# A change to a kernel

A Trainium2 kernel in raw Bass. Each change is traced through the code before it is run; then its result is given, and at the end why.

## The inputs

From the reference program:

~~~python
D_MODEL = 1024
BATCH = 1
SEQ = 256
DEPTH = 2
CHUNK = 64
N_A = DEPTH // 2
N_B = DEPTH - N_A
N_DENSE = (DEPTH + 1) // 2
N_MOE = DEPTH // 2
GMLP_CHUNK = 128
A_FFN = 6 * D_MODEL
A_HALF = A_FFN // 2
A_GROUPS = 8
A_GROUP_DIM = A_HALF // A_GROUPS
B_HEAD_DIM = 64
B_HEADS = D_MODEL // B_HEAD_DIM
Q_BLOCK = 128
D_FF = ((8 * D_MODEL // 3 + 255) // 256) * 256
N_EXPERTS = 8
TOP_K = 2
D_EXPERT = 7 * D_MODEL // 2
RMS_EPS = 1e-6
NEG_INF = -1e30
HEAD_DIM = 64
ROT_DIM = HEAD_DIM // 4
ROPE_THETA = 500000.0
DIL_GROUPS = ((128, 1), (512, 4), (2048, 16))
HEADS_PER_DIL_GROUP = 2
N_HEADS_A = len(DIL_GROUPS) * HEADS_PER_DIL_GROUP
N_HEADS_B = 6
N_HEADS_M = 4
MOBA_BLOCK = 256
MOBA_TOPK = 3
MOBA_Q_CHUNK = 32
N_MEM = 256
D_FF_2 = 4 * D_MODEL
N_BRANCH = 3
WIDTH_A = N_HEADS_A * HEAD_DIM
WIDTH_A_OUT = HEADS_PER_DIL_GROUP * HEAD_DIM
WIDTH_B = N_HEADS_B * HEAD_DIM
WIDTH_M = N_HEADS_M * HEAD_DIM
D_IN = 3 * WIDTH_A + 3 * WIDTH_B + WIDTH_M + N_BRANCH * D_MODEL
def setup_inputs(seed=0):
    out = dict(first_inputs(seed))
    for name, value in second_inputs(seed + 1).items():
        if name != "x":
            out[name + "_2"] = value
    return out
def setup_inputs(seed=0):
    import zlib
    import numpy as np
    out = dict(_drawn_inputs(seed))
    spreads = {}
    factors = {'a_v_norm_g': 3.173,
     'kv_norm_g': 8.0,
     'kv_b_f': 3.658,
     'k_norm_g': 3.925,
     'b_norm_g': 4.478,
     'q_norm_g': 8.0,
     'norm_mix_2': 3.945,
     'norm_mem_2': 8.0}
    for name, (base, spread) in spreads.items():
        noise = np.random.default_rng([zlib.crc32(name.encode()), seed]).standard_normal(out[name].shape)
        drawn = base * np.exp(spread * noise) if base else spread * noise
        out[name] = jnp.asarray(drawn.astype(out[name].dtype))
    for name, factor in factors.items():
        out[name] = (out[name] * factor).astype(out[name].dtype)
    return out
~~~

## The kernel

This version passes the check below. Parts that the changes do not touch are left out, as marked.

~~~python
from contextlib import ExitStack
import concourse.bass as bass
from concourse import mybir
F32 = mybir.dt.float32
F32R = mybir.dt.float32r
BF16 = mybir.dt.bfloat16
I32 = mybir.dt.int32
U32 = mybir.dt.uint32
ALU = mybir.AluOpType
ACT = mybir.ActivationFunctionType
AX = mybir.AxisListType
P = 128
S = 256
NT = S // P
D = 1024
KC = D // P
BANK = 512
EPS = 1e-6
DEPTH = 2
HD = 64
# ... lines 21 to 23 left out
NA = A_HALF // BANK
D_FF = 2816
NF = D_FF // 256
HEADS = D // HD
N_EXP = 8
D_EXP = 3584
NS = D_EXP // BANK
SLOTS = P
D_FF2 = 4096
NU = D_FF2 // BANK
W_A, W_B, W_M = 384, 384, 256
NQ = (3 * W_A + 3 * W_B + W_M) // BANK
NG = 3 * D // BANK
H_A, H_B, H_M = 2, 6, 4
ROT = 8
UNIT = 2048
RING = 3
# ... lines 41 to 44 left out
C_SIN = C_COS + NT * ROT
N_CST = C_SIN + NT * ROT
G_A, G_F, G_KV, G_B, G_BT = 0, 8, 16, 24, 32
# ... lines 48 to 53 stand in the diff
    two = lambda *k: [(*k, 0), (*k, 1)]
    for c in range(NA):
        first += two("av", c)
    first += two("au", 0)
    for c in range(1, NA):
        first += two("au", c) + two("ad", c - 1)
    first += two("ad", NA - 1)
    first += two("fu", 0)
    for c in range(1, NF):
        first += two("fu", c) + [("fd", c - 1)]
    first += [("fd", NF - 1)]
    for name, c in QKVG:
        first += two(name, c)
    first += [("bo", i) for i in range(4)]
# ... lines 68 to 75 stand in the diff
        layer += two("mu", c) + two("md", c - 1)
    layer += two("md", NU - 1)
    return first, layer
FIRST, LAYER = unit_numbers()
N_FIRST, N_LAYER = len(FIRST), len(LAYER)
UNITS = {k: n for n, k in enumerate(FIRST)}
UNITS.update({k: N_FIRST + n for n, k in enumerate(LAYER)})
# ... lines 83 to 92 left out
T_LAYER = ([("nX", g) for g in range(4)] + [("nMem", g) for g in range(4)]
           + [("qT2", g) for g in range(4)] + [("kT2", g) for g in range(4)]
           + [("oT2", g) for g in range(3)] + [("yT", g) for g in range(4)] + [("nU", g) for g in range(4)]
# ... lines 96 to 99 left out
def number_fills():
    last = [None, None]
    for where, keys in (("first", T_FIRST), ("layer", T_LAYER)):
        if where == "layer":
            last = [None, None]
        for n, k in enumerate(keys):
            bank = k[-1] % 2
            T_NUM[k] = n + (len(T_FIRST) if where == "layer" else 0)
# ... lines 108 to 111 left out
H_FIRST = [k for k in T_FIRST if k[0] not in NOT_SPLIT]
H_LAYER = [k for k in T_LAYER if k[0] not in NOT_SPLIT]
# ... lines 114 to 120 stand in the diff
NORMS = {k: n for n, k in enumerate(["A", "V", "F", "KV", "K", "Q", "M", "X", "Mem", "U"])}
LATE = {k: n for n, k in enumerate(["A", "F", "KV", "M", "X", "Mem", "U"])}
# ... lines 123 to 134 left out
def items_first():
    out = []
    for t in range(NT):
        n = 8 // (t + 1)
        for h0 in range(0, HEADS, n):
# ... lines 140 to 142 left out
def items_layer():
    out = []
    for t in range(NT):
# ... lines 146 to 158 left out
        else:
            out += [(t, a[0:1]), (t, a[1:2]), (t, b[0:3]), (t, b[3:6])]
# ... lines 161 to 166 stand in the diff
            b_w_in, b_w_out, m_w_router, m_w_in, m_w_out, w_in_2, w_proj_2, w_out_2, w_mem_kv_2, w_up_2, w_down_2,
            out):
    ctx = ExitStack()
    with ctx:
# ... lines 171 to 175 left out
        w_hi = sb("w_hi", [P, RING, UNIT], F32R)
        w_lo = sb("w_lo", [P, RING, UNIT], F32R)
        h = sb("h", [P, NT, D])
        xr = sb("xr", [P, NT, D])
        x_hi = sb("x_hi", [P, KC, S], F32R)
        x_lo = sb("x_lo", [P, KC, S], F32R)
        t_hi = sb("t_hi", [P, KC, S], F32R)
        t_lo = sb("t_lo", [P, KC, S], F32R)
        gu = sb("gu", [P, NT, BANK])
        pr = sb("pr", [P, NT, BANK])
        arena = sb("arena", [P, 6 * NT * D])
        qz = sb("qz", [P, HEADS, S])
        kT = sb("kT", [P, KC, S])
        cst = sb("cst", [P, N_CST])
        sml = sb("sml", [P, N_SML])
        gcur = sb("gcur", [P, 3 * KC])
        identb = sb("identb", [P, P], BF16)
        maskb = sb("maskb", [P, N_MASK, P], BF16)
        wf = sb("wf", [P, KC, HEADS])
        wr = sb("wr", [P, KC, N_EXP])
        wr2 = sb("wr2", [P, KC, 2 * N_EXP], F32R)
        ss = sb("ss", [P, NT])
        var = sb("var", [P, 2 * HEADS])
        sd = sb("sd", [P, 2 * HEADS])
        rs = sb("rs", [P, 2 * HEADS])
# ... lines 201 to 203 left out
        sums = sb("sums", [P, NT, HEADS])
        rsum = sb("rsum", [P, NT, HEADS])
# ... lines 206 to 225 left out
        sel = slab(5).rearrange("p (h j) -> p h j", h=HEADS)
# ... lines 227 to 245 left out
        gates = slab(1, NT * 16, at=D + 144).rearrange("p (t n) -> p t n", t=NT)
# ... lines 247 to 249 left out
        km = qkv[:, :, NQ * BANK:NQ * BANK + 2 * W_M]
# ... lines 251 to 254 left out
        Y = ctx.enter_context(nc.psum_tensor("Y", [P, 4, BANK], F32))
        U = ctx.enter_context(nc.psum_tensor("U", [P, 2, BANK], F32))
        T = ctx.enter_context(nc.psum_tensor("T", [P, 2, BANK], F32))
# ... lines 258 to 260 left out
        pT_sb = pr[:, :, :].rearrange("p a n -> p (a n)")
        def pair(n):
# ... lines 263 to 269 stand in the diff
        s_wsp = sem("s_wsp")
        s_gv = sem("s_gv")
# ... lines 272 to 280 left out
        lo_ready = sem("lo_ready")
        unit_used = sem("unit_used")
        t_filled = sem("t_filled")
        t_split = sem("t_split")
# ... lines 285 to 291 left out
        proj_out = sem("proj_out")
# ... lines 293 to 310 left out
        o_done = sem("o_done")
        pj_sums = sem("pj_sums")
# ... lines 313 to 341 left out
        def used(key, l=None):
            n = UNITS[key] + 1
            return n if l is None else l * N_LAYER + n
        def filled(key, l=None):
            n = T_NUM[key] + 1
            return n if l is None else l * N_TL + n
        def split(key, l=None):
            n = H_NUM[key] + 1
            return n if l is None else l * N_HL + n
        def proj(key, l=None):
            n = PROJ[key] + 1
            return n if l is None else l * N_PL + n
        def hid(key, l=None):
            n = HID[key] + 1
            return n if l is None else l * NU + n
        def norm_no(key, l=None):
            n = NORMS[key] + 1
            return n if l is None else l * 3 + n
        def xr_no(key, l=None):
            n = XRS[key] + 1
            return n if l is None else l * 3 + n
        def rs_no(key, l=None):
# ... lines 364 to 367 left out
        def sums_no(key, l=None):
# ... lines 369 to 374 left out
        def unit_slot(u):
            return u % RING
# ... lines 377 to 380 left out
        def _(sp):
# ... lines 382 to 410 left out
            for u, key in enumerate(FIRST):
                if u >= RING:
                    sp.wait_ge(lo_ready, u + 1 - RING)
                if key[0] == "fu":
                    both = raw[:, unit_slot(u), :].rearrange("p (kc ab n) -> p ab kc n", kc=4, ab=2)
                    for ab in range(2):
                        sp.dma_start(both[:, ab], f_in[key[1], key[2], ab]).then_inc(loaded[unit_slot(u)], 16)
                    continue
                source = first_src[key[0]](*key[1:])
                sp.dma_start(dst(u, source), source).then_inc(loaded[unit_slot(u)], 16)
# ... lines 421 to 425 left out
            with sp.Fori(0, npass) as ps:
                with sp.Fori(0, N_EXP) as e:
                    base = sp.snap((ps * N_EXP + e) * N_EU)
                    for k, key in enumerate(EXPERT):
                        if k == E_RAW - RING:
                            sp.wait_ge(lo_ready, N_FIRST)
# ... lines 432 to 442 left out
            with sp.Fori(0, DEPTH) as l:
                sp.wait_ge(e_lo, units)
                for key in LAYER:
# ... lines 446 to 449 left out
                    sp.wait_ge(lo_ready, l * N_LAYER + (u + 1 - RING))
                    source = layer_src[key[0]](l, *key[1:])
                    sp.dma_start(dst(u, source), source).then_inc(loaded[unit_slot(u)], 16)
# ... lines 453 to 456 left out
        def _(pool):
# ... lines 458 to 460 left out
            pool.dma_start(wf[:, :, :], kv_w[:, 2 * D:2 * D + HEADS].rearrange("(kc p) n -> p kc n", p=P)).then_inc(s_wf, 16)
# ... lines 462 to 468 left out
        def _(act):
            at = [0]
            def hi(u, l=None):
# ... lines 472 to 474 left out
                if u >= RING:
                    n = u + 1 - RING
                    act.wait_ge(unit_used, n if l is None else l * N_LAYER + n)
                act.activation(w_hi[:, s, :], raw[:, s, :], ACT.Copy).then_inc(hi_ready, 1)
            def ahead(key, l=None):
                end = N_FIRST if l is None else N_FIRST + N_LAYER
                while at[0] < min(UNITS[key] + AHEAD + 1, end):
                    hi(at[0], l)
                    at[0] += 1
# ... lines 484 to 488 left out
            def split_rows(name, dest, gain, l=None, groups=4, start=0):
                for g in range(start, groups):
                    act.wait_ge(t_filled, filled((name, g), l))
                    b = T_BANK[name, g]
                    if gain is None:
                        last = act.activation(dest[:, 2 * g:2 * g + 2, :].rearrange("p k n -> p (k n)"), T[:, b, :], ACT.Copy)
                    else:
                        for i in range(2):
                            kc = 2 * g + i
                            last = act.activation(dest[:, kc, :], T[:, b, i * S:(i + 1) * S], ACT.Copy,
                                                  scale=gain[:, kc:kc + 1])
                    last.then_inc(t_split, 1)
            def gains(c):
                return sml[:, c:c + KC]
            def evac(key, dest, func, banks, norm, l=None):
                ahead((*key, 1), l)
                act.wait_ge(unit_used, used((*key, 1), l))
                for t in range(NT):
                    last = act.activation(dest(t), banks[t], func, scale=late(norm, t))
                last.then_inc(proj_out, 1)
            def hidden(key, func, norm, l=None, width=BANK):
                ahead((*key, 0 if key[1] == 0 else 1), l)
                act.wait_ge(unit_used, used((*key, 1), l))
# ... lines 512 to 524 left out
            def softmax(items, beside, l=None):
                beside(-1)
                for i in range(-1, len(items)):
                    if i >= 0:
                        beside(i)
                        pT_copy(i, l)
                    if i + 1 == len(items):
                        break
                    t, outs = items[i + 1]
                    act.wait_ge(mx_ready, item_no(i + 1, l))
                    at_col = 0
                    for j, (o, tiles) in enumerate(outs):
                        w = len(tiles) * P
                        last = act.activation(p_sb[:, at_col:at_col + w], logit_bank[:, at_col:at_col + w], ACT.Exp,
                                              bias=nmx[:, (i + 1) % 2, j:j + 1], accum_out=sums[:, t, o:o + 1])
                        at_col += w
                    last.then_inc(p_ready, 1)
            def pT_copy(i, l):
                act.wait_ge(p_turned, item_no(i, l))
                act.activation(pT_sb[:, 0:BANK], U[:, 0, :], ACT.Copy).then_inc(pT_a, 1)
# ... lines 545 to 548 left out
            split_rows("nA", x_hi, gains(G_A), start=2)
            ahead(("av", 0, 0))
            root("A", NT)
            for c in range(NA):
                evac(("av", c), lambda t: v_a[:, t, c * BANK:(c + 1) * BANK], ACT.Gelu, pair(c), "A")
# ... lines 554 to 563 left out
            ahead(("ad", NA - 1, 1))
            split_rows("nF", x_hi, gains(G_F))
# ... lines 566 to 569 left out
            ahead(("fd", NF - 1))
            split_rows("nKV", x_hi, gains(G_KV))
            root("KV", NT)
            def evac_part(key, banks):
                name, c = key
                dest = {"kv": (k_t, v_t), "bi": (q_t, gate_t)}[name][c // 2]
                evac(key, lambda t: dest[:, t, c % 2 * BANK:(c % 2 + 1) * BANK],
                     ACT.Sigmoid if name == "bi" and c >= 2 else ACT.Copy, banks, "KV")
            evac_part(QKVG[0], pair(0))
            split_rows("nB", t_hi, gains(G_B))
            evac_part(QKVG[1], pair(1))
            ahead(("bi", 0, 0))
            root("K", 2 * HEADS)
            for n in range(2, 4):
                evac_part(QKVG[n], pair(n))
            ahead(("kv", 2, 0))
            root("Q", 2 * HEADS)
            ahead(("kv", 2, 1))
            act.wait_ge(f_z, 1)
            act.activation(fe[0:HEADS, :], fa[0:HEADS, :], ACT.Exp).then_inc(f_e, 1)
            evac_part(("kv", 2), side)
# ... lines 591 to 600 stand in the diff
            split_rows("nM", x_hi, gains(G_M))
            root("M", NT)
            act.wait_ge(r_diff, 1)
            act.activation(gw[:, :, 1:2], gw[:, :, 0:1], ACT.Exp).then_inc(r_exp, 1)
            act.wait_ge(unit_used, N_FIRST)
            act.sem_inc(e_used, RING)
            def gather_hi(b, n):
                act.wait_ge(e_gath, n)
                act.activation(x_hi[:, 4 * b:4 * b + 4, 0:SLOTS], Y[:, 3 - b, :].rearrange("p (k n) -> p k n", k=4),
                               ACT.Copy).then_inc(e_ghi, 1)
            def output():
                for n in range(2):
                    last = act.activation(ye[:, n * BANK:(n + 1) * BANK], Y[:, n, :], ACT.Copy)
                last.then_inc(e_y, 1)
            npass = act.alloc_register("npass")
            with act.Fori(0, npass) as ps:
                g0 = act.snap(ps * (2 * (N_EXP + 1)))
                with act.Fori(0, N_EXP) as e:
# ... lines 619 to 624 left out
                    def e_hi_next():
                        nonlocal k
                        s = unit_slot(k)
                        act.wait_ge(e_loaded[k % E_RAW], ld + (k // E_RAW + 1) * 16)
                        act.wait_ge(e_used, base + (k + 1))
                        act.activation(w_hi[:, s, :], e_raw(k), ACT.Copy).then_inc(e_hi, 1)
# ... lines 631 to 640 left out
                    for s in range(NS):
# ... lines 642 to 649 left out
                        act.activation(t_hi[:, 4 * (s % 2):4 * (s % 2) + 4, 0:SLOTS],
# ... lines 651 to 657 left out
            with act.Fori(0, DEPTH) as l:
# ... lines 659 to 663 left out
                split_rows("nX", x_hi, gcur[:, 0:KC], l)
                ahead(("in", 0, 0), l)
                root("X", NT, l)
                for c in range(NQ):
                    evac(("in", c), lambda t: qkv[:, t, c * BANK:(c + 1) * BANK], ACT.Copy, pair(c), "X", l)
                    if c == 1:
# ... lines 670 to 676 stand in the diff
                    ahead((*key, hf), l)
                ahead_gate(0)
                evac_gate(0)
                ahead_gate(2)
# ... lines 681 to 690 stand in the diff
                split_rows("nU", x_hi, gcur[:, 2 * KC:3 * KC], l)
                root("U", NT, l)
# ... lines 693 to 695 left out
                ahead(("md", NU - 1, 1), l)
# ... lines 697 to 699 left out
        def _(dve):
# ... lines 701 to 706 left out
            def lo(u, l=None):
                s = unit_slot(u)
                dve.wait_ge(hi_ready, u + 1 if l is None else l * N_LAYER + (u + 1))
                dve.tensor_tensor(w_lo[:, s, :], raw[:, s, :], w_hi[:, s, :].bitcast(F32), ALU.subtract).then_inc(lo_ready, 1)
            def ahead(key, l=None):
                end = N_FIRST if l is None else N_FIRST + N_LAYER
                while at[0] < min(UNITS[key] + AHEAD + 1, end):
                    lo(at[0], l)
                    at[0] += 1
# ... lines 716 to 734 left out
            def split_rows(name, hi_d, lo_d, gain, l=None, groups=4, start=0):
                for g in range(start, groups):
                    dve.wait_ge(t_split, split((name, g), l))
                    b = T_BANK[name, g]
                    if gain is None:
                        sl = slice(2 * g, 2 * g + 2)
                        last = dve.tensor_tensor(lo_d[:, sl, :].rearrange("p k n -> p (k n)"), T[:, b, :],
                                                 hi_d[:, sl, :].rearrange("p k n -> p (k n)").bitcast(F32), ALU.subtract)
                    else:
                        for i in range(2):
                            kc = 2 * g + i
                            last = dve.scalar_tensor_tensor(lo_d[:, kc, :], T[:, b, i * S:(i + 1) * S], gain[:, kc:kc + 1],
                                                            hi_d[:, kc, :].bitcast(F32), ALU.mult, ALU.subtract)
                    last.then_inc(t_done, 1)
# ... lines 749 to 766 left out
            def add_residual(key, l=None):
# ... lines 768 to 770 left out
                dve.wait_ge(unit_used, used(key, l))
# ... lines 772 to 779 left out
            def softmax(items, beside, finish, l=None):
                for i in range(-1, len(items)):
                    if i >= 0:
                        n = sum(len(o[1]) for o in items[i][1]) * P
                        dve.wait_ge(p_turned, item_no(i, l))
                        dve.tensor_copy(pT_sb[:, BANK:n], U[:, 1, 0:n - BANK]).then_inc(pT_v, 1)
                    if i + 1 < len(items):
                        outs = items[i + 1][1]
                        w = len(outs[0][1]) * P
                        dve.wait_ge(l_filled, item_no(i + 1, l))
                        dve.tensor_reduce(nmx[:, (i + 1) % 2, 0:len(outs)],
                                          logit_bank[:, 0:len(outs) * w].rearrange("p (o w) -> p o w", w=w),
                                          AX.X, ALU.max, negate=True).then_inc(mx_ready, 1)
                    beside(i)
                    if i >= 0 and (i + 1 == len(items) or items[i + 1][0] != items[i][0]):
                        dve.wait_ge(pv_done, item_no(i, l))
                        finish(items[i][0])
            def over_sums(t, n):
                order(dve.reciprocal(rsum[:, t, 0:n], sums[:, t, 0:n]))
                return dve.tensor_tensor(xr[:, t, 0:n * HD].rearrange("p (o d) -> p o d", d=HD),
                                         o_bank[:, 0:n * HD].rearrange("p (o d) -> p o d", d=HD),
                                         rsum[:, t, 0:n].unsqueeze(2).to_broadcast([P, n, HD]), ALU.mult)
# ... lines 802 to 813 left out
            for c in range(NA):
# ... lines 815 to 822 left out
                dve.wait_ge(proj_out, proj(("av", c)))
# ... lines 824 to 876 left out
            def head_norm(rows, key, after):
# ... lines 878 to 885 left out
                for t in range(NT):
                    r3 = rows[:, t, :].rearrange("p (o d) -> p o d", d=HD)
                    last = dve.tensor_tensor(r3, r3, rs[:, t * HEADS:(t + 1) * HEADS].unsqueeze(2).to_broadcast([P, HEADS, HD]),
                                             ALU.mult)
                last.then_inc(v_ready, 1)
            ahead(("kv", 0, 1))
            split_rows("nB", t_hi, t_lo, gains(G_B))
            ahead(("kv", 1, 1))
            dve.wait_ge(proj_out, proj(("kv", 1)))
            head_norm(k_t, "K", ("bi", 0, 0))
            ahead(("bi", 1, 1))
            dve.wait_ge(proj_out, proj(("bi", 1)))
# ... lines 898 to 900 left out
            order(dve.tensor_copy(fe[0:HEADS, :], T[0:HEADS, 0, S:2 * S]))
            dve.tensor_tensor(fz[0:HEADS, :], T[0:HEADS, 0, 0:S], fe[0:HEADS, :], ALU.mult).then_inc(t_done, 1)
            dve.wait_ge(t_done, filled(("fT", 0)))
            order(dve.tensor_scalar(fz[0:HEADS, :], fz[0:HEADS, :], sml[0:HEADS, G_BF:G_BF + 1], None, ALU.add))
            order(dve.tensor_scalar(fe[0:HEADS, :], fz[0:HEADS, :], -1.0, None, ALU.mult))
            dve.tensor_tensor(fa[0:HEADS, :], fe[0:HEADS, :], fz[0:HEADS, :], ALU.min).then_inc(f_z, 1)
            ahead(("kv", 2, 1))
            dve.wait_ge(f_e, 1)
            dve.tensor_scalar(fa[0:HEADS, :], fe[0:HEADS, :], 1.0, None, ALU.add).then_inc(f_z, 1)
# ... lines 910 to 914 left out
            order(dve.scalar_tensor_tensor(fa[0:HEADS, :], fz[0:HEADS, :], 0.0, fe[0:HEADS, :], ALU.min, ALU.subtract))
            dve.tensor_tensor_scan(ncum[0:HEADS, :], ones2[0:HEADS, :], fa[0:HEADS, :], 0.0, ALU.mult, ALU.subtract).then_inc(ncum_ready, 1)
            ahead(("kv", 3, 0))
            dve.wait_ge(s_zero, 1)
            for g in range(4):
                dve.wait_ge(t_filled, filled(("qT", g)))
                for half in range(2):
                    r = slice(half * HD, (half + 1) * HD)
# ... lines 923 to 925 left out
                last.then_inc(t_done, 1)
            ahead(("kv", 3, 1))
# ... lines 928 to 941 stand in the diff
            split_rows("oT", x_hi, x_lo, None)
            add_residual(("bo", 3))
            after_h(3)
            split_rows("nM", x_hi, x_lo, gains(G_M))
# ... lines 946 to 979 left out
            order(dve.memset(gates, 0.0))
            dve.memset(place, -1.0)
            dve.memset(comb, 0.0).then_inc(e_comb, 1)
            order(dve.tensor_tensor(gates[:, :, 0:N_EXP], gate1, gate2, ALU.add))
# ... lines 984 to 997 left out
            def gather_lo(b, n):
                dve.wait_ge(e_ghi, n)
                dve.tensor_tensor(x_lo[:, 4 * b:4 * b + 4, 0:SLOTS], Y[:, 3 - b, :].rearrange("p (k n) -> p k n", k=4),
                                  x_hi[:, 4 * b:4 * b + 4, 0:SLOTS].bitcast(F32), ALU.subtract).then_inc(e_glo, 1)
            def put_back(j, n, banks):
                dve.wait_ge(e_scat, n)
                hs = h[:, j // 2, j % 2 * BANK:(j % 2 + 1) * BANK]
                dve.tensor_tensor(hs, hs, banks[j], ALU.add).then_inc(e_add, 1)
            in_loop = [Y[:, 2, :], Y[:, 3, :], Y[:, 2, :], Y[:, 3, :]]
            with dve.Fori(0, npass) as ps:
                dispatch(0)
                with dve.Fori(0, N_EXP) as e:
# ... lines 1010 to 1014 left out
                    def e_lo_next():
# ... lines 1016 to 1018 left out
                        dve.tensor_tensor(w_lo[:, s, :], e_raw(k), w_hi[:, s, :].bitcast(F32), ALU.subtract).then_inc(e_lo, 1)
# ... lines 1020 to 1027 left out
                    for s in range(NS):
# ... lines 1029 to 1035 left out
                        dve.tensor_tensor(t_lo[:, sl, 0:SLOTS], T[:, s % 2, :].rearrange("p (k n) -> p k n", k=4),
                                          t_hi[:, sl, 0:SLOTS].bitcast(F32), ALU.subtract).then_inc(e_tlo, 1)
# ... lines 1038 to 1048 left out
            with dve.Fori(0, DEPTH) as l:
                at[0] = N_FIRST
                steps[0], steps[1] = 0, dve.snap(l * V_STEPS_LAYER + first_steps)
                dve.tensor_copy(gcur[:, :], sml[:, bass.ds(l * (3 * KC) + G_L, 3 * KC)]).then_inc(g_cur, 1)
# ... lines 1053 to 1055 left out
                dve.wait_ge(unit_used, l * N_LAYER + N_FIRST)
# ... lines 1057 to 1061 left out
                split_rows("nX", x_hi, x_lo, gcur[:, 0:KC], l)
                ahead(("in", 0, 0), l)
                row_scale(h, "X", l)
                ahead(("in", 1, 1), l)
                split_rows("nMem", t_hi, t_lo, gcur[:, KC:2 * KC], l)
                dve.wait_ge(s_mem, l * 16 + 16)
                row_scale(memr, "Mem", l)
                ahead(("mk", 0, 1), l)
                dve.wait_ge(proj_out, proj(("in", NQ - 1), l))
# ... lines 1071 to 1085 left out
                def ahead_gate(b):
                    key, hf = gate_unit(b)
                    ahead((*key, hf), l)
                ahead_gate(0)
                for g in range(4):
                    dve.wait_ge(t_filled, filled(("qT2", g), l))
                    for half in range(2):
                        r = slice(half * HD, (half + 1) * HD)
# ... lines 1094 to 1097 left out
                ahead_gate(1)
                for g in range(4):
                    dve.wait_ge(t_filled, filled(("kT2", g), l))
                    dve.tensor_copy(kT[:, 2 * g:2 * g + 2, :].rearrange("p k n -> p (k n)"),
                                    T[:, T_BANK["kT2", g], :]).then_inc(t_done, 1)
# ... lines 1103 to 1113 stand in the diff
                        last = dve.tensor_tensor(gs, gs, src(t, n), ALU.mult)
                    return last
# ... lines 1116 to 1126 stand in the diff
                dve.wait_ge(branch, l * 4 + 2)
                for t in range(NT):
                    last = dve.tensor_tensor(xr[:, t, :], gat[:, t, 0:D], gat[:, t, 2 * D:3 * D], ALU.add)
# ... lines 1130 to 1136 stand in the diff
                    dve.wait_ge(branch, l * 4 + 3 + t)
                    dve.tensor_tensor(xr[:, t, :], xr[:, t, :], gat[:, t, D:2 * D], ALU.add).then_inc(xr_ready, 1)
                ahead(("pj", 1), l)
                split_rows("yT", x_hi, x_lo, None, l)
                ahead(("pj", 2), l)
                add_residual(("wo", 3), l)
                after_h(l * 2 + 5)
                split_rows("nU", x_hi, x_lo, gcur[:, 2 * KC:3 * KC], l)
# ... lines 1145 to 1148 left out
                ahead(("md", NU - 1, 1), l)
# ... lines 1150 to 1153 left out
            dve.wait_ge(unit_used, N_FIRST + DEPTH * N_LAYER)
# ... lines 1155 to 1168 left out
        def _(pe):
            def products(acc, a_hi, a_lo, b_hi, b_lo, first, last):
                pe.matmul(acc, a_hi, b_hi, start=first, stop=False)
# ... lines 1172 to 1189 stand in the diff
            def beside_unit(key, hf, first, a_hi, a_lo, l=None):
# ... lines 1191 to 1196 stand in the diff
                pe.wait_ge(lo_ready, used(key, l))
                for t in range(NT):
                    for q in range(2):
                        for n in range(2):
                            w = slice(q * D + n * BANK, q * D + (n + 1) * BANK)
                            tok = slice(t * P, (t + 1) * P)
                            last = products(Y[:, 2 * t + n, :], a_hi[:, q, tok], a_lo[:, q, tok], w_hi[:, s, w], w_lo[:, s, w],
# ... lines 1204 to 1206 left out
                last.then_inc(unit_used, 1)
# ... lines 1208 to 1212 left out
            def turn_rows(name, rows, l=None, groups=4):
                for g in range(groups):
# ... lines 1215 to 1230 left out
            def project(key, n, a_hi, a_lo, l=None, fresh=None):
                if n >= 2:
                    pe.wait_ge(proj_out, proj(key, l) - 2)
                up(key, pair(n), a_hi, a_lo, l, fresh)
# ... lines 1235 to 1265 left out
            def softmax(items, value, beside, l=None):
                def logits(i):
                    if i >= 1:
                        pe.wait_ge(p_ready, item_no(i - 1, l))
                    c = 0
                    for o, tiles in items[i][1]:
                        for head, kp, kt, v, mask, forget in tiles:
                            dst = logit_bank[:, c:c + P]
                            q = qz[:, head, items[i][0] * P:(items[i][0] + 1) * P]
                            keys = slice(kt * P, (kt + 1) * P)
                            last = pe.matmul(dst, q, kT[:, kp, keys], start=True, stop=forget is None and mask is None)
                            if forget is not None:
                                last = pe.matmul(dst, sel[:, forget, :], ncum[:, keys], start=False, stop=mask is None)
                            if mask is not None:
                                last = pe.matmul(dst, identb[:, :], maskb[:, mask, :], start=False, stop=True)
                            c += P
                    last.then_inc(l_filled, 1)
                logits(0)
                beside(-1)
                for i in range(len(items)):
                    t, outs = items[i]
                    pe.wait_ge(p_ready, item_no(i, l))
                    n = sum(len(tiles) for _, tiles in outs)
                    for j in range(n):
                        last = pe.transpose(U[:, j // 4, j % 4 * P:(j % 4 + 1) * P], p_sb[:, j * P:(j + 1) * P], ident)
                    last.then_inc(p_turned, 1)
                    if i + 1 < len(items):
                        logits(i + 1)
                    beside(i)
                    pe.wait_ge(pT_a, item_no(i, l))
                    pe.wait_ge(pT_v, item_no(i, l))
                    if i >= 1 and items[i - 1][0] != t:
                        pe.wait_ge(o_done, o_no(t - 1, l))
                    j = 0
                    for o, tiles in outs:
                        for m, tile in enumerate(tiles):
                            last = pe.matmul(o_bank[:, o * HD:(o + 1) * HD], pT_sb[:, j * P:(j + 1) * P], value(tile),
                                             start=m == 0, stop=m == len(tiles) - 1)
                            j += 1
                    last.then_inc(pv_done, 1)
# ... lines 1306 to 1317 left out
            pe.wait_ge(proj_out, proj(("av", NA - 1)))
# ... lines 1319 to 1324 left out
            for n in range(4):
                project(QKVG[n], n, *((x_hi, x_lo) if QKVG[n][0] == "kv" else (t_hi, t_lo)), fresh={0: "nKV", 2: "nB"}.get(n))
# ... lines 1327 to 1330 left out
            for n, part in enumerate((x_hi, x_lo)):
                for kc in range(KC):
                    last = pe.matmul(bank[0:HEADS, 0:S], wf[:, kc, :], part[:, kc, :].bitcast(F32),
                                     start=n == 0 and kc == 0, stop=n == 1 and kc == KC - 1)
            pe.wait_ge(f_diag, 1)
            for t in range(NT):
                last = pe.matmul(bank[0:HEADS, S + t * P:S + (t + 1) * P], ones[:, 0:HEADS], diag[:, t, :], start=True, stop=True)
# ... lines 1338 to 1346 left out
            for hf in range(2):
                beside_unit(("kv", 2), hf, True, x_hi, x_lo)
            pe.wait_ge(v_ready, NT + 1)
            turn_heads("kT", k_t)
            beside_unit(("kv", 3), 0, False, x_hi, x_lo)
            pe.wait_ge(v_ready, NT + 2)
            turn_heads("qT", q_t)
            beside_unit(("kv", 3), 1, False, x_hi, x_lo)
            pe.wait_ge(t_done, filled(("qT", 3)))
            pe.wait_ge(proj_out, proj(("bi", 1)))
# ... lines 1357 to 1364 stand in the diff
            pe.wait_ge(t_done, filled(("oT", 3)))
            for i in range(4):
                down(("bo", i), x_hi[:, 2 * i:2 * i + 2, :], x_lo[:, 2 * i:2 * i + 2, :], i == 0, i == 3)
# ... lines 1368 to 1371 left out
            for t in range(NT):
                for n, part in enumerate((x_hi, x_lo)):
                    for kc in range(KC):
                        last = pe.matmul(U[:, t, 0:2 * N_EXP], part[:, kc, t * P:(t + 1) * P], wr2[:, kc, :],
                                         start=n == 0 and kc == 0, stop=n == 1 and kc == KC - 1)
# ... lines 1377 to 1392 left out
            def put_back(j, bank):
                t, n = j // 2, j % 2
                pe.matmul(bank, comb[:, t * P:(t + 1) * P], ye[:, n * BANK:(n + 1) * BANK],
                          start=True, stop=True).then_inc(e_scat, 1)
            npass = pe.alloc_register("npass")
            with pe.Fori(0, npass) as ps:
# ... lines 1399 to 1401 left out
                with pe.Fori(0, N_EXP) as e:
# ... lines 1403 to 1407 left out
                    tok = slice(0, SLOTS)
# ... lines 1409 to 1471 left out
            with pe.Fori(0, DEPTH) as l:
                pe.wait_ge(h_done, l * 2 + 4)
                turn_rows("nX", h, l)
                for c in range(NQ):
                    project(("in", c), c, x_hi, x_lo, l, fresh="nX" if c == 0 else None)
# ... lines 1477 to 1479 left out
                pe.wait_ge(t_done, filled(("nMem", 3), l))
                project(("mk", 0), NQ, t_hi, t_lo, l)
# ... lines 1482 to 1487 stand in the diff
                a0, b0, m0 = 0, 3 * W_A, 3 * W_A + 3 * W_B
                q_at = [(qkv, a0 + i * P) for i in range(3)] + [(qkv, b0 + i * P) for i in range(3)] + [(qkv, m0 + i * P) for i in range(2)]
                k_at = [(qkv, a0 + W_A + i * P) for i in range(3)] + [(qkv, b0 + W_B + i * P) for i in range(3)] + [(km, i * P) for i in range(2)]
                for name, cols in (("qT2", q_at), ("kT2", k_at)):
# ... lines 1492 to 1498 left out
                    gates(1 if name == "qT2" else 2)
                pe.wait_ge(t_done, filled(("kT2", 3), l))
                def value(tile):
# ... lines 1502 to 1511 stand in the diff
                    s = unit_slot(UNITS[u])
                    tok = slice(t * P, (t + 1) * P)
# ... lines 1514 to 1527 stand in the diff
                        pe.wait_ge(branch, l * 4 + 1)
                    for t in range(NT):
                        last = branch_part(kc, t)
                    last.then_inc(signal, 1)
                pe.wait_ge(lo_ready, used(("pj", 2), l))
                for t, signal in ((0, pj_sums), (1, unit_used)):
                    for kc in (4, 5):
                        last = branch_part(kc, t)
                    last.then_inc(signal, 1)
# ... lines 1537 to 1539 left out
                for i in range(4):
                    down(("wo", i), x_hi[:, 2 * i:2 * i + 2, :], x_lo[:, 2 * i:2 * i + 2, :], i == 0, i == 3, l)
# ... lines 1542 to 1593 left out
~~~

## The check

Each version is built for the chip and then run in the instruction-level simulator with its race detector on. The run must end, and the outputs must be finite and agree with the reference within bounds. A version can fail by a data race, a semaphore race, a deadlock, NaN or inf, wrong values, a read of memory that it has not written, or a refusal by the build. The simulator fills memory that was never written with NaN and refuses most reads of bytes that still belong to an earlier tile. The race detector takes semaphore waits and drains, with what follows from them, as order. Queue order serves between TensorE's matmuls and transposes, except in the row-tile case below; on another engine it does not order a compute instruction's write after an earlier compute instruction's read, whatever the distance. It also counts as data races, when nothing orders them, two engines on one PSUM bank and 32-partition quadrant, reads included; two matmuls from different row tiles of one tiling mode into one bank and quadrant; and two Pool instructions in which different Q7 cores both read or both write the same 16 partitions, the cores being counted from each operand's start partition. A wait on an engine's compute instruction covers its earlier compute instructions. Most reads of SBUF or PSUM bytes last written under another tensor's name are refused, padding included.

## Change 1, to the kernel above

~~~diff
--- before.py
+++ after.py
@@ -48,6 +48,7 @@
 G_M = 40
 G_K, G_Q, G_BF, G_L = 48, 49, 50, 51
 N_SML = G_L + DEPTH * 3 * KC
+GATES = [0, 1, 4, 5, 2, 3]
 QKVG = [("kv", 0), ("kv", 1), ("bi", 0), ("bi", 1), ("kv", 2), ("kv", 3), ("bi", 2), ("bi", 3)]
 def unit_numbers():
     first, layer = [], []
@@ -68,8 +69,8 @@
     for c in range(NQ):
         layer += two("in", c)
     layer += two("mk", 0)
-    for c in range(NQ, NQ + NG):
-        layer += two("in", c)
+    for c in GATES:
+        layer += two("in", NQ + c)
     layer += [("pj", i) for i in range(3)] + [("wo", i) for i in range(4)]
     layer += two("mu", 0)
     for c in range(1, NU):
@@ -114,7 +115,7 @@
 H_NUM = {k: n for n, k in enumerate(H_FIRST + H_LAYER)}
 N_HL = len(H_LAYER)
 PROJ = {k: n for n, k in enumerate([("av", c) for c in range(NA)] + QKVG + [("in", c) for c in range(NQ)] + [("mk", 0)]
-                                   + [("in", c) for c in range(NQ, NQ + NG)])}
+                                   + [("in", NQ + c) for c in GATES])}
 N_PL = NQ + NG + 1
 HID = {k: n for n, k in enumerate([("au", c) for c in range(NA)] + [("fu", c) for c in range(NF)]
                                   + [("mu", c) for c in range(NU)])}
@@ -161,6 +162,8 @@
         out.append((t, m))
     return out
 ITEMS1, ITEMS2 = items_first(), items_layer()
+BESIDE1 = [[0], [1], [2], [3], [4, 5], [6, 7], []]
+BESIDE2 = [[6, 7], [8, 9], [10, 11], [12, 13], [14, 15], [16, 17], [18, 19], [20], [21]]
 N_I1, N_I2 = len(ITEMS1), len(ITEMS2)
 V_STEPS_LAYER = 21
 def program(nc, x, mem, cst_d, masks_d, sml_d, gv_d, gm_d, gfin_d, a_w_in, a_w_spatial, a_w_out, f_w_in, f_w_out, kv_w,
@@ -263,7 +266,7 @@
             return [U[:, t, :] for t in range(NT)] if n % 2 == 0 else [Y[:, t, :] for t in range(NT)]
         side = [Y[:, NT + t, :] for t in range(NT)]
         def gate_unit(b):
-            return ("in", NQ + b // 2), b % 2
+            return ("in", NQ + GATES[b // 2]), b % 2
         s_const = sem("s_const")
         s_x = sem("s_x")
         s_mask = sem("s_mask")
@@ -591,10 +594,11 @@
             act.wait_ge(f_z, 2)
             act.activation(fe[0:HEADS, :], fa[0:HEADS, :], ACT.Ln).then_inc(f_e, 1)
             def beside1(i):
-                if i in (-1, 1, 3):
-                    evac_part(QKVG[5 + (i + 1) // 2], side)
-                if i < 3:
-                    ahead(("bi", 2 + (i + 1) // 2, (i + 1) % 2))
+                if i in (-1, 3, 5):
+                    evac_part(QKVG[{-1: 5, 3: 6, 5: 7}[i]], side)
+                if BESIDE1[i + 1]:
+                    u = BESIDE1[i + 1][-1] // 2
+                    ahead(("bi", 2 + u // 2, u % 2))
             softmax(ITEMS1, beside1)
             split_rows("oT", x_hi, None)
             ahead(("bo", 3))
@@ -670,7 +674,8 @@
                         split_rows("nMem", t_hi, gcur[:, KC:2 * KC], l)
                         root("Mem", NT, l)
                 evac(("mk", 0), lambda t: km[:, t, :], ACT.Copy, pair(NQ), "Mem", l)
-                def evac_gate(c):
+                def evac_gate(n):
+                    c = GATES[n]
                     evac(("in", NQ + c), lambda t: gat[:, t, c * BANK:(c + 1) * BANK], ACT.Sigmoid, side, "X", l)
                 def ahead_gate(b):
                     key, hf = gate_unit(b)
@@ -681,10 +686,11 @@
                 def beside2(i):
                     if i >= 0 and i % 2 == 0:
                         evac_gate(1 + i // 2)
-                    ahead_gate(4 + i)
+                    ahead_gate(min(4 + i, 10))
                 softmax(ITEMS2, beside2, l)
+                ahead_gate(11)
+                split_rows("oT2", t_hi, None, l, groups=3)
                 evac_gate(NG - 1)
-                split_rows("oT2", x_hi, None, l, groups=3)
                 ahead(("pj", 2), l)
                 split_rows("yT", x_hi, None, l)
                 ahead(("wo", 3), l)
@@ -928,14 +934,15 @@
             def output_gate(t):
                 dve.tensor_tensor(xr[:, t, :], xr[:, t, :], gate_t[:, t, :], ALU.mult).then_inc(xr_ready, 1)
             def finish1(t):
-                if t == NT - 1:
+                over_sums(t, HEADS).then_inc(o_done, 1)
+            def beside1(i):
+                if BESIDE1[i + 1]:
+                    u = BESIDE1[i + 1][-1] // 2
+                    ahead(("bi", 2 + u // 2, u % 2))
+                if i == N_I1 - 1:
                     dve.wait_ge(o_done, o_no(0))
                     dve.wait_ge(proj_out, proj(("bi", 3)))
                     output_gate(0)
-                over_sums(t, HEADS).then_inc(o_done, 1)
-            def beside1(i):
-                if i < 3:
-                    ahead(("bi", 2 + (i + 1) // 2, (i + 1) % 2))
             softmax(ITEMS1, beside1, finish1)
             dve.wait_ge(o_done, o_no(1))
             output_gate(1)
@@ -1103,11 +1110,10 @@
                 ahead_gate(2)
                 def finish2(t):
                     over_sums(t, H_A + H_B + H_M).then_inc(o_done, 1)
-                softmax(ITEMS2, lambda i: ahead_gate(4 + i), finish2, l)
+                softmax(ITEMS2, lambda i: ahead_gate(min(4 + i, 10)), finish2, l)
                 dve.wait_ge(o_done, o_no(1, l))
                 dve.sem_inc(xr_ready, 1)
-                split_rows("oT2", x_hi, x_lo, None, l, groups=3)
-                dve.wait_ge(proj_out, proj(("in", NQ + NG - 1), l))
+                split_rows("oT2", t_hi, t_lo, None, l, groups=3)
                 def gate_branch(br, t, src):
                     for n in range(2):
                         gs = gat[:, t, br * D + n * BANK:br * D + (n + 1) * BANK]
@@ -1116,11 +1122,12 @@
                 sums_Y = lambda t, n: Y[:, 2 * t + n, :]
                 sums_UT = lambda t, n: (U, T)[t][:, n, :]
                 ahead(("pj", 0), l)
-                dve.wait_ge(pj_sums, l * 3 + 1)
+                dve.wait_ge(proj_out, proj(("in", NQ + GATES[-1]), l))
+                dve.wait_ge(unit_used, used(("pj", 0), l))
                 for t in range(NT):
                     last = gate_branch(0, t, sums_Y)
                 last.then_inc(branch, 1)
-                dve.wait_ge(pj_sums, l * 3 + 2)
+                dve.wait_ge(pj_sums, l * 2 + 1)
                 for t in range(NT):
                     last = gate_branch(2, t, sums_UT)
                 last.then_inc(branch, 1)
@@ -1130,7 +1137,7 @@
                 order(last)
                 for t in range(NT):
                     if t == 0:
-                        dve.wait_ge(pj_sums, l * 3 + 3)
+                        dve.wait_ge(pj_sums, l * 2 + 2)
                     else:
                         dve.wait_ge(unit_used, used(("pj", 2), l))
                     gate_branch(1, t, sums_Y).then_inc(branch, 1)
@@ -1172,18 +1179,21 @@
                 pe.matmul(acc, a_lo, b_hi, start=False, stop=False)
                 return pe.matmul(acc, a_hi, b_lo, start=False, stop=last)
             def up_unit(key, hf, banks, a_hi, a_lo, l=None, fresh=None):
-                s = unit_slot(UNITS[(*key, hf)])
                 if fresh:
                     pe.wait_ge(t_done, filled((fresh, 2 * hf + 1), l))
                 pe.wait_ge(lo_ready, used((*key, hf), l))
                 for t in range(NT):
-                    for q in range(4):
-                        kc = 4 * hf + q
-                        w = slice(q * BANK, (q + 1) * BANK)
-                        tok = slice(t * P, (t + 1) * P)
-                        last = products(banks[t], a_hi[:, kc, tok], a_lo[:, kc, tok], w_hi[:, s, w], w_lo[:, s, w],
-                                        kc == 0, kc == KC - 1)
+                    last = up_tile(key, hf, t, banks, a_hi, a_lo)
                 last.then_inc(unit_used, 1)
+            def up_tile(key, hf, t, banks, a_hi, a_lo):
+                s = unit_slot(UNITS[(*key, hf)])
+                for q in range(4):
+                    kc = 4 * hf + q
+                    w = slice(q * BANK, (q + 1) * BANK)
+                    tok = slice(t * P, (t + 1) * P)
+                    last = products(banks[t], a_hi[:, kc, tok], a_lo[:, kc, tok], w_hi[:, s, w], w_lo[:, s, w],
+                                    kc == 0, kc == KC - 1)
+                return last
             def up(key, banks, a_hi, a_lo, l=None, fresh=None):
                 for hf in range(2):
                     up_unit(key, hf, banks, a_hi, a_lo, l, fresh)
@@ -1191,6 +1201,14 @@
                 if hf == 0 and not first:
                     pe.wait_ge(proj_out, proj(key, l) - 1)
                 up_unit(key, hf, side, a_hi, a_lo, l)
+            def beside_half(key, hf, t, a_hi, a_lo, l=None):
+                if t == 0:
+                    if hf == 0:
+                        pe.wait_ge(proj_out, proj(key, l) - 1)
+                    pe.wait_ge(lo_ready, used((*key, hf), l))
+                last = up_tile(key, hf, t, side, a_hi, a_lo)
+                if t == NT - 1:
+                    last.then_inc(unit_used, 1)
             def down(key, a_hi, a_lo, first, final, l=None, banks=None):
                 u = UNITS[key]
                 s = unit_slot(u)
@@ -1357,8 +1375,9 @@
             pe.wait_ge(ncum_ready, 1)
             pe.wait_ge(s_bf, 2)
             def beside1(i):
-                if i < 3:
-                    beside_unit(("bi", 2 + (i + 1) // 2), (i + 1) % 2, False, t_hi, t_lo)
+                for n in BESIDE1[i + 1]:
+                    u, t = n // NT, n % NT
+                    beside_half(("bi", 2 + u // 2), u % 2, t, t_hi, t_lo)
             softmax(ITEMS1, lambda tile: v_t[:, tile[2], tile[3][1] * HD:(tile[3][1] + 1) * HD], beside1)
             pe.wait_ge(xr_ready, xr_no("O"))
             turn_rows("oT", xr)
@@ -1482,6 +1501,12 @@
                 def gates(b):
                     key, hf = gate_unit(b)
                     beside_unit(key, hf, b == 0, x_hi, x_lo, l)
+                def gates_half(n):
+                    key, hf = gate_unit(n // NT)
+                    beside_half(key, hf, n % NT, x_hi, x_lo, l)
+                def beside2(i):
+                    for n in BESIDE2[i + 1]:
+                        gates_half(n)
                 gates(0)
                 pe.wait_ge(v_ready, l + (NT + 3))
                 pe.wait_ge(proj_out, proj(("mk", 0), l))
@@ -1502,10 +1527,12 @@
                     which, head = tile[3]
                     rows, c = {"a": (qkv, a0 + 2 * W_A), "b": (qkv, b0 + 2 * W_B), "m": (km, W_M)}[which]
                     return rows[:, tile[2], c + head * HD:c + (head + 1) * HD]
-                softmax(ITEMS2, value, lambda i: gates(4 + i), l)
+                softmax(ITEMS2, value, beside2, l)
+                gates_half(2 * (2 * NG) - 2)
                 pe.wait_ge(o_done, o_no(1, l))
                 pe.wait_ge(xr_ready, xr_no("O2", l))
                 turn_rows("oT2", xr, l, groups=3)
+                gates_half(2 * (2 * NG) - 1)
                 pe.wait_ge(t_done, filled(("oT2", 2), l))
                 def branch_part(kc, t):
                     u, q = ("pj", kc // 2), kc % 2
@@ -1514,14 +1541,16 @@
                     for n in range(2):
                         w = slice(q * D + n * BANK, q * D + (n + 1) * BANK)
                         acc = (U, T)[t][:, n, :] if kc in (1, 2) else Y[:, 2 * t + n, :]
-                        last = products(acc, x_hi[:, kc, tok], x_lo[:, kc, tok], w_hi[:, s, w], w_lo[:, s, w],
+                        last = products(acc, t_hi[:, kc, tok], t_lo[:, kc, tok], w_hi[:, s, w], w_lo[:, s, w],
                                         kc in (0, 1, 3), kc in (0, 2, 5))
                     return last
                 pe.wait_ge(lo_ready, used(("pj", 0), l))
-                for kc, signal in ((0, pj_sums), (1, unit_used)):
+                for kc in (1, 0):
+                    if kc == 0:
+                        pe.wait_ge(proj_out, proj(("in", NQ + GATES[-1]), l))
                     for t in range(NT):
                         last = branch_part(kc, t)
-                    last.then_inc(signal, 1)
+                last.then_inc(unit_used, 1)
                 pe.wait_ge(lo_ready, used(("pj", 1), l))
                 for kc, signal in ((2, pj_sums), (3, unit_used)):
                     if kc == 3:
~~~

### Trace

1. Hunks in order.
 - `GATES = [0, 1, 4, 5, 2, 3]` is added. LAYER, PROJ and `gate_unit` take the gate projections in that order.
 - BESIDE1 and BESIDE2 list half units (one token tile each) placed beside the softmax items.
 - ACT `beside1`, `evac_gate`, `beside2` and the tail: evacuation points move, and oT2 is split into `t_hi` before the last gate evacuation.
 - DVE `finish1`/`beside1`: the wait and `output_gate(0)` move. Its layer softmax caps `ahead_gate` at 10, and oT2 goes to `t_lo`. The `proj_out` wait moves, and `pj_sums` counts 2 a layer.
 - PE: `up_tile` and `beside_half` are new, half units run in both softmaxes and around `turn_rows("oT2")`, and branch order becomes kc 1, 0 with operands `t_hi`/`t_lo`.

2. Constants. NQ = 2560/512 = 5, NG = 6, so there are 12 gate units and 24 halves. `items_first` gives 2 items for t=0 and 4 for t=1, so N_I1 = 6 and i runs -1..5; BESIDE1 has 7 entries. BESIDE2 has 9 entries, which fits 8 items; some of `items_layer` is left out, but the old `gates(4 + i)` had to reach unit 11 from i = 7, which confirms N_I2 = 8. PE runs whole units 0, 1, 2, then halves 6..21, then 22 and 23: each of 6..23 once.

3. Numbering. Does a wait count units in another order than PE issues them? LAYER lists `("in", NQ + c)` for c in GATES, PROJ does the same, and `gate_unit(b)` gives `GATES[b // 2]`. `evac_gate(n)` takes `c = GATES[n]` and writes `gat` columns c*512. The source comes from the key, so column and weight stay paired. UNITS, PROJ and issue order agree.

4. AHEAD is in left-out lines. The old DVE code calls `ahead(("pj", 0), l)` and then blocks on the third `pj_sums`, which PE gives only after lo of pj2; the look-ahead is therefore at least 2. With RING = 3, hi(u+2) waits for `unit_used` of u, that is, all units before u. Take 2.

5. `beside1` on PE: i=-1 half 0, i=0 half 1 (unit 0 ends), i=1 and 2 unit 1, i=3 unit 2, i=4 unit 3. Does the `side` pair get overwritten early? Half 0 waits `proj(("bi",2)) - 1`, the kv3 evacuation that ACT does at i=-1. Half 4 at i=3 waits for bi2, evacuated by ACT in `beside1(3)`, which itself needs unit 1, finished at PE i=2. bi3 is evacuated at ACT i=5, with unit 3 done at PE i=4. No cycle appears.

6. Look-ahead there: ACT at i=1 asks for unit 1, so hi of unit 3 needs unit 0 used, done at PE i=0. At i=3 the request needs unit 1 used (PE i=2); at i=4 it needs unit 2 (PE i=3). At i=0 and 2 the call repeats a unit and does nothing. DVE mirrors it and waits only on hi.

7. Half units and accumulation. `beside_half` runs t=0 and t=1 apart, with logits and PV matmuls between. Could a start flag clear a live sum? `side[t]` is `Y[:, 2 + t, :]`, one whole bank per t, with start only at kc 0 and stop at kc 7. The Trainium skill's PSUM page says a first matmul clears bits only in its own bank and quadrants. The names for logit and output banks are left out, but those groups already stood beside open `side` groups between the two hf units. The `lo_ready` wait at t=0 precedes t=1 on the PE queue, and `unit_used` rises at t=1 only, so the weight slot stays held.

8. DVE `output_gate(0)` in `beside1(5)`: it waits `o_no(0)`, given by `finish1(0)`, and bi3, given by ACT `beside1(5)`. ACT reaches that after exp of item 5, whose `mx_ready` DVE raised at i=4. DVE has already issued its pT copy for item 5, so PE can reach PV. `over_sums(1)` follows in `finish1(1)`. `output_gate(1)` keeps its `o_no(1)` wait, and xr_ready still rises twice.

9. Layer softmax. At i=0 ACT evacuates gate 1 (units 2, 3, done at PE i=-1); PE half 8 waits for it. At i=2 gate 2; at i=4 gate 3; at i=6 gate 4 (units 8, 9, done at PE i=5), and half 20 at PE i=6 waits for that. `ahead_gate(10)` at i=6 converts through unit 12 and needs unit 9. At i=7 the cap makes the call empty; uncapped, 11 would need unit 10 before PE i=7 ends it.

10. Tail. PE issues half 22: lo of unit 11 already exists from the i=6 call. Then `o_done`, `xr_ready`, turn oT2. ACT: `ahead_gate(11)` converts 13 and needs unit 10, done at PE i=7; it then splits into `t_hi`. DVE splits into `t_lo`, freeing T banks for group 2. Half 23 follows, ACT evacuates gate 5, then `ahead(("pj", 2))` does hi 14 after unit 11. DVE's `ahead(("pj", 0))` takes lo 13 and 14. Nothing waits in a ring.

11. Does writing `t_hi` race with its old readers? On PE those are the mk matmuls, earlier on its queue; ACT waits `t_filled` of oT2, a later PE signal, and DVE waits `t_split`, which follows from it. `x_hi`, still read by half 23, is not written until yT, whose `t_filled` follows half 23. The branch matmuls wait `t_done` for oT2 group 2, which covers both parts and kc 0..5.

12. PSUM in the branches. kc=1 writes U for t=0 and T for t=1: U's readers passed pT_a and pT_v, and T's oT2 readers are closed by `t_done`. Meanwhile ACT may read Y banks 2, 3 for gate 5: other banks. kc=0 writes all of Y after `pe.wait_ge(proj_out, proj(("in", NQ + GATES[-1]), l))`. Banks 0 and 1, if they hold logits, are freed by the last p_ready.

13. Signals: `unit_used` for pj0 rises after kc=0, t=1; DVE waits for it and then reads Y. kc=2 adds to U/T, started at kc=1, stop at 2, and raises pj_sums to l*2+1. kc=3 waits branch l*4+1 before touching Y. kc 4, 5 for t=0 give l*2+2, and t=1 gives unit_used. Two increments per layer match the waits, all from PE. The `gat` reads are covered by the moved `proj_out` wait, ahead of the first `gate_branch`.

14. Weighing: no fault stands. The riskiest new access is kc=0 of pj0 overwriting `side` banks that ACT may still evacuate; the `proj_out` wait before it closes that. Left-out lines (AHEAD, bank aliases) leave a small doubt. The forecast is a pass.

Verdict before the run: it passes the check (chance of passing: 88 in 100).

### Result

The version passed the check.

## Why change 1 passed

A near version failed with a data race:

~~~text
RaceCondition: Single-core race (core 0)
WRITE(x_hi) without proper synchronization with prior op READ(x_hi) which is PE instruction #7940, but this WRITE is only synchronized with PE instructions through #7937.
Prior Instruction I-9407 :  PE Matmult out=[dt.float32@Y_set+1536:[[2048, 128], [1, 512]]] in=[dt.float32r@w_lo_set+2048:[[6144, 128], [1, 512]], dt.float32r@x_hi_set+1152:[[2048, 128], [1, 128]]] start_tensor_calc=False stop_tensor_calc=False tile_size=(128, 128) tile_position=(0, 0) 
[cut]
~~~

From that version to this one:

~~~diff
--- before.py
+++ after.py
@@ -690,5 +690,5 @@
                 softmax(ITEMS2, beside2, l)
                 ahead_gate(11)
-                split_rows("oT2", x_hi, None, l, groups=3)
+                split_rows("oT2", t_hi, None, l, groups=3)
                 evac_gate(NG - 1)
                 ahead(("pj", 2), l)
@@ -1114,5 +1114,5 @@
                 dve.wait_ge(o_done, o_no(1, l))
                 dve.sem_inc(xr_ready, 1)
-                split_rows("oT2", x_hi, x_lo, None, l, groups=3)
+                split_rows("oT2", t_hi, t_lo, None, l, groups=3)
                 def gate_branch(br, t, src):
                     for n in range(2):
@@ -1542,5 +1542,5 @@
                         w = slice(q * D + n * BANK, q * D + (n + 1) * BANK)
                         acc = (U, T)[t][:, n, :] if kc in (1, 2) else Y[:, 2 * t + n, :]
-                        last = products(acc, x_hi[:, kc, tok], x_lo[:, kc, tok], w_hi[:, s, w], w_lo[:, s, w],
+                        last = products(acc, t_hi[:, kc, tok], t_lo[:, kc, tok], w_hi[:, s, w], w_lo[:, s, w],
                                         kc in (0, 1, 3), kc in (0, 2, 5))
                     return last
~~~

The place most easily broken is the destination of the oT2 split. Half units 22 and 23 of the last gate read `x_hi` and `x_lo`, and `gates_half(2 * (2 * NG) - 1)` now stands after `turn_rows("oT2", xr, l, groups=3)`. ACT's split waits only for `t_filled`, which the turn's transposes raise, so a matmul issued after them is not covered by that wait.

In the passing version the split writes `t_hi` and `t_lo`. Their earlier readers on PE, the mk matmuls, precede the turn on the PE queue, so the same wait covers them. `branch_part` reads `t_hi`/`t_lo` after `pe.wait_ge(t_done, filled(("oT2", 2), l))`. `x_hi` is next written by the yT split, whose fill comes after half 23 on PE.

The near version wrote `x_hi`. Its message names a write of `x_hi` against PE instruction #7940, synchronized only through #7937. The read is a matmul of an `x_hi` slice with start and stop both False into `Y_set+1536`; that is bank 3, `side[1]`, and `x_hi_set+1152` is kc 4 of token tile 1, which is the third product of half 23, three instructions past #7937. The message does not print the writing instruction, but the oT2 split is the write of `x_hi` that the three changed places move away.

The deciding rule is the check's: a wait on an engine's compute instruction covers its earlier compute instructions, not later ones.

On a chip. No chip run of this version is shown, and a pass in the simulator leaves that open.

The trace in hindsight. Step 11 decided it: it names `x_hi`, "still read by half 23", and closes both the new destination and the later yT write. Step 10 gives the issue order behind it.

Step 10 has one slip: with AHEAD taken as 2, lo of unit 11 comes from the i=5 call (`ahead_gate(9)`), and the i=6 call adds unit 12; the conclusion that it already exists stands. Step 14 ranks "kc=0 of pj0 overwriting `side` banks" as riskiest; the near version's run points instead to step 11's place, though the `proj_out` wait does close step 14's.

Step 4 took AHEAD as 2 from a lower bound, and steps 6, 9 and 10 rest on it. Step 7 leaves the logit and output bank names open. Step 2 infers 8 layer items because part of `items_layer` is left out. The pass settles these doubts for the simulator only.

To carry over. When matmuls are moved behind the transposes whose semaphore releases a split, check that the split's destination is not an operand of those moved matmuls: the wait covers only PE work up to the signalling transpose.
